# A change to a kernel

A Trainium2 kernel in Tile. Each change is traced through the code before it is run; then its result is given, and at the end why.

## The inputs

From the reference program:

~~~python
D_MODEL = 2048
BATCH = 1
SEQ = 256
DEPTH = 1
CHUNK = 64
Q_BLOCK = 128
ML_HEADS = 4
ML_DQK = 128
ML_DV = 256
ML_CONV = 4
GATE_CAP = 15.0
DA_HEADS = 8
DA_DH = 64
DA_DV = 2 * DA_DH
ROPE_DIM = DA_DH // 4
ROPE_THETA = 500000.0
ML_WIDTH = ML_HEADS * ML_DV
DA_WIDTH = DA_HEADS * DA_DV
MIX_WIDTH = ML_WIDTH + DA_WIDTH
IN_SPLITS = (ML_HEADS * ML_DQK, ML_HEADS * ML_DQK, ML_WIDTH, ML_WIDTH, ML_HEADS, ML_HEADS,
             DA_HEADS * 2 * DA_DH, DA_HEADS * 2 * DA_DH, DA_WIDTH)
N_IN = (4 * ML_HEADS * ML_DQK // 2) + 2 * ML_WIDTH + 2 * ML_HEADS + 4 * DA_HEADS * DA_DH + DA_WIDTH
D_FF = ((8 * D_MODEL + 3 * 256 - 1) // (3 * 256)) * 256
kernel_name = "hybrid_mlstm_diffattn_chunk_causal_block"
_drawn_inputs = setup_inputs
def setup_inputs(seed: int = 0) -> dict:
    key = jax.random.key(seed)
    ks = jax.random.split(key, 24)
    f32 = jnp.float32
    nrm = lambda k, shape, s: jax.random.normal(k, shape, f32) * s
    x = jax.random.normal(ks[0], (BATCH, SEQ, D_MODEL), f32)
    c = jax.random.normal(ks[1], (BATCH, D_MODEL), f32)
    offset = jax.random.randint(ks[2], (BATCH, 1), 0, 4096, dtype=jnp.int32)
    positions = offset + jnp.arange(SEQ, dtype=jnp.int32)[None, :]
    gate_b = jnp.concatenate([nrm(ks[10], (DEPTH, ML_HEADS), 0.1),
                              3.0 + nrm(ks[11], (DEPTH, ML_HEADS), 0.5)], axis=-1)
    return {
        "x": x,
        "c": c,
        "positions": positions,
        "norm1_w": 1.0 + nrm(ks[3], (DEPTH, D_MODEL), 0.02),
        "norm2_w": 1.0 + nrm(ks[4], (DEPTH, D_MODEL), 0.02),
        "w_ada": nrm(ks[5], (DEPTH, D_MODEL, 6 * D_MODEL), 0.5 * D_MODEL ** -0.5),
        "b_ada": nrm(ks[6], (DEPTH, 6 * D_MODEL), 0.02),
        "w_in": nrm(ks[7], (DEPTH, D_MODEL, N_IN), D_MODEL ** -0.5),
        "mlstm_conv_w": nrm(ks[8], (DEPTH, ML_CONV, 2 * ML_HEADS * ML_DQK), 0.5),
        "mlstm_conv_b": nrm(ks[9], (DEPTH, 2 * ML_HEADS * ML_DQK), 0.02),
        "mlstm_gate_b": gate_b,
        "mlstm_norm_w": 1.0 + nrm(ks[12], (DEPTH, ML_HEADS, ML_DV), 0.02),
        "q_norm_w": 1.0 + nrm(ks[13], (DEPTH, DA_DH), 0.02),
        "k_norm_w": 1.0 + nrm(ks[14], (DEPTH, DA_DH), 0.02),
        "lambda_q1": nrm(ks[15], (DEPTH, DA_DH), 0.1),
        "lambda_k1": nrm(ks[16], (DEPTH, DA_DH), 0.1),
        "lambda_q2": nrm(ks[17], (DEPTH, DA_DH), 0.1),
        "lambda_k2": nrm(ks[18], (DEPTH, DA_DH), 0.1),
        "subln_w": 1.0 + nrm(ks[19], (DEPTH, DA_DV), 0.02),
        "w_out": nrm(ks[20], (DEPTH, MIX_WIDTH, D_MODEL), MIX_WIDTH ** -0.5),
        "w_gate_up": nrm(ks[21], (DEPTH, D_MODEL, 2 * D_FF), D_MODEL ** -0.5),
        "w_down": nrm(ks[22], (DEPTH, D_FF, D_MODEL), D_FF ** -0.5),
    }
def setup_inputs(seed=0):
    import zlib
    import numpy as np
    out = dict(_drawn_inputs(seed))
    spreads = {}
    factors = {'norm1_w': 8.0,
     'norm2_w': 8.0,
     'mlstm_conv_b': 8.0,
     'mlstm_norm_w': 8.0,
     'q_norm_w': 8.0,
     'k_norm_w': 8.0,
     'lambda_q1': 8.0,
     'lambda_k1': 8.0,
     'lambda_q2': 8.0,
     'lambda_k2': 8.0,
     'subln_w': 8.0}
    for name, (base, spread) in spreads.items():
        noise = np.random.default_rng([zlib.crc32(name.encode()), seed]).standard_normal(out[name].shape)
        drawn = base * np.exp(spread * noise) if base else spread * noise
        out[name] = __import__('jax').numpy.asarray(drawn.astype(out[name].dtype))
    for name, factor in factors.items():
        out[name] = (out[name] * factor).astype(out[name].dtype)
    return out
~~~

## The kernel

This version passes the check below. Parts that the changes do not touch are left out, as marked.

~~~python
import math
import numpy as np
import concourse.bass as bass
import concourse.tile as tile
from concourse import mybir
from concourse.masks import make_identity
from concourse._compat import with_exitstack
F32 = mybir.dt.float32
F32R = mybir.dt.float32r
BF16 = mybir.dt.bfloat16
I32 = mybir.dt.int32
AF = mybir.ActivationFunctionType
ALU = mybir.AluOpType
AX = mybir.AxisListType
P = 128
D = 2048
NEG = -1.0e30
EPS = 1e-6
LAM0 = 0.8 - 0.6 * math.exp(-0.3 * 0)
MAGIC = 12582912.0
TP = 2.0 * math.pi
NSLAB = 31
NADA = 4
NRAW = 3
NHL = 4
HI_AHEAD = 0
VFORCE = 0.3
LO_LATE = True
AHEAD = 2
BANKS = 4
def on_pe(s, p):
    return (s == 1 and p % 3 != 2) or s == 2 or (s == 0 and p < PE0)
PE0 = 4
TICK = 2.62
DMA_COST = 3.1
VMAX = AMAX = 2.3
VADA = 1.8
DQ, DK, DV, MQ, MK, MV, MO = (0, 1), (2, 3), (4, 5), 6, 7, (8, 9), (10, 11)
EARLY = (DQ[0], DK[0], MQ, MK, DQ[1], DK[1])
LATE = (DV[0], DV[1], MV[0], MV[1], MO[0], MO[1])
FILL = 2
SWEEPS = (
    (EARLY + LATE, 0, 1), (EARLY + LATE, 1, 2), (EARLY + LATE, 2, 4), (LATE[6 - FILL:], 4, 6),
    (EARLY, 4, 8), (LATE[:6 - FILL], 4, 8), (LATE[6 - FILL:], 6, 8),
)
SQ0, SQ1 = True, False
FPAIRS = 6
FSWEEPS = ((0, 2), (2, 5), (5, 8))
_FIELDS = [
    ("n1", 16), ("n2", 16), ("bada", 96), ("cw", 32), ("cb", 8), ("gb", 16), ("mn", 8),
    ("qwr", 32), ("kwr", 32), ("qwc", 1), ("kwc", 1), ("sub", 1), ("ifq", 16), ("cc", 16), ("lam", 256),
]
OFF = {}
_o = 0
for _n, _w in _FIELDS:
    OFF[_n] = (_o, _w)
    _o += _w
NPAR = _o
def _parts(value, lsbs):
    out = []
    for lsb in lsbs:
        q = math.floor(value / 2.0 ** lsb) * 2.0 ** lsb if lsb is not None else value
        out.append(float(np.float32(q)))
        value -= q
    return out
class Work:
    def __init__(self, name, gen, after):
        self.name, self.gen, self.after = name, gen, after
        self.need = next(gen)
        self.last = -9
class Plan:
    def __init__(self):
        self.now = 0
        self.works = []
        self.done = {}
        self.free = BANKS
        self.freed = 0
        self.v = self.a = self.p = 0.0
        self.t = self.dma = 0.0
    def add(self, name, gen, after=()):
        self.works.append(Work(name, gen, after))
    def mark(self, name):
        self.done[name] = self.now
    def ok(self, name):
        return self.done.get(name, 1 << 30) < self.now
    def rel(self, n):
        self.freed += n
    def next_half(self):
        self.now += 1
        self.free += self.freed
        self.freed = 0
        t = max(TICK / 2 + self.p, self.v - AHEAD * TICK, self.a - AHEAD * TICK)
        self.t += t
        self.p = 0.0
        self.v = max(self.v - t, 0.0)
        self.a = max(self.a - t, 0.0)
    def load(self, mb):
        self.dma = max(self.dma, self.t) + mb * DMA_COST
        return self.dma + 2.0
    def needed(self, names):
        todo, out = list(names), set()
        while todo:
            n = todo.pop()
            out.add(n)
            for w in self.works:
                if w.name == n:
                    todo += [x for x in w.after if x not in out]
        return out
    def run(self, force=False, only=None):
        for w in list(self.works):
            if only is not None and w.name not in only:
                continue
            if not force and (self.v > VMAX or self.a > AMAX):
                break
            if w.last + (w.need > 0) >= self.now or w.need > self.free or not all(self.ok(x) for x in w.after):
                continue
            self.free -= w.need
            w.last = self.now
            try:
                w.need = next(w.gen)
            except StopIteration:
                self.works.remove(w)
                self.mark(w.name)
    def until(self, names, idle=lambda: None):
        n = 0
        while not all(x in self.done for x in names):
            self.next_half()
            self.run(force=True, only=self.needed(names))
            idle()
            n += 1
            assert n < 400, (names, [(w.name, w.after, w.need) for w in self.works], self.free)
@with_exitstack
def tile_block(ctx, tc, x, c, pos, par, w_ada, w_in, w_gt, w_out, w_gu, w_dn, out):
    nc = tc.nc
    cp = ctx.enter_context(tc.tile_pool(name="cp", bufs=1))
    sm = ctx.enter_context(tc.tile_pool(name="sm", bufs=2))
    wp = ctx.enter_context(tc.tile_pool(name="wp", bufs=2))
    sl = ctx.enter_context(tc.tile_pool(name="sl", bufs=NSLAB))
    psA = ctx.enter_context(tc.tile_pool(name="psA", bufs=2, space=bass.MemoryType.PSUM))
    psM = ctx.enter_context(tc.tile_pool(name="psM", bufs=BANKS, space=bass.MemoryType.PSUM))
    ctx.enter_context(tc.manual_schedule())
    plan = Plan()
    def fs(ap):
        return math.prod(ap.shape[1:])
    def tt(o, a, b, op):
        nc.vector.tensor_tensor(o, a, b, op=op)
        plan.v += fs(o) / 960 + 0.07
    def stt(o, a, s, b, op0, op1, accum=None):
        nc.vector.scalar_tensor_tensor(out=o, in0=a, scalar=s, in1=b, op0=op0, op1=op1, accum_out=accum)
        plan.v += fs(o) / 960 + 0.07
    def ts(o, a, s1, s2, op0, op1=None):
        if op1 is None:
            nc.vector.tensor_scalar(o, a, s1, None, op0=op0)
        else:
            nc.vector.tensor_scalar(o, a, s1, s2, op0=op0, op1=op1)
        plan.v += fs(o) / 1920 + 0.07
    def red(o, a, op, negate=False):
        nc.vector.tensor_reduce(o, a, axis=AX.X, op=op, negate=negate)
        plan.v += fs(a) / 960 + 0.07
    def rec(o, a):
        nc.vector.reciprocal(o, a)
        plan.v += fs(o) / 120 + 0.07
    def act(o, a, func, bias=None, scale=None, accum=None):
        kw = {}
        if bias is not None:
            kw["bias"] = bias
        if scale is not None:
            kw["scale"] = scale
        if accum is not None:
            kw["accum_out"] = accum
        nc.scalar.activation(o, a, func, **kw)
        n = sum(y is not None and not isinstance(y, float) for y in (bias, scale, accum))
        plan.a += fs(o) / 1200 + 0.07 + 0.09 * n
    def mm(o, l, r, start, stop, passes=4, **kw):
        nc.tensor.matmul(o, l, r, start=start, stop=stop, **kw)
        plan.p += passes * max(fs(r), 64) / 2400
    def tr(o, a):
        nc.tensor.transpose(o, a, ident[:])
        plan.p += 0.06
    def slab(name, dt=F32):
        return sl.tile([P, 1024], dt, name=name, tag="slab")
    def misc(name):
        return psM.tile([P, 512], F32, name=name, tag="misc")
    def const(shape, name, dt=F32):
        return cp.tile(shape, dt, name=name)
    def tok(t, i):
        return t[:, i * 512:(i + 1) * 512]
    part = const([P, NPAR - 256], "part")
    nc.sync.dma_start(part[:], par[:, :NPAR - 256])
    def par_(name):
        o, w = OFF[name]
        return part[:, o:o + w]
    posi = const([P, 2], "posi", I32)
    nc.sync.dma_start(posi[:], pos[:, :])
    crow = wp.tile([P, 2048], F32, name="crow", tag="raw", bufs=NRAW)
    nc.sync.dma_start(crow[0:1, :], c[:, :])
    xs = {}
    x_v = x.rearrange("(t p) (c n) -> c p t n", p=P, n=512)
    def load_x(cb, again=""):
        xs[cb] = slab(f"x{cb}{again}")
        nc.sync.dma_start(xs[cb].rearrange("p (t n) -> p t n", t=2), x_v[cb])
        plan.load(0.5)
    for cb in range(4):
# ... lines 204 to 249 left out
    gemv = {}
    ada_next = [0, 0]
    ada_ready = []
    def ada_dma(n=None):
        while ada_next[0] < len(items) and ada_next[0] < ada_next[1] + NADA and (n is None or n > 0):
            s, p, q = items[ada_next[0]]
            t = sl.tile([P, 1024], F32, name=f"ada{s}_{p}_{q}", tag="ada", bufs=NADA)
            nc.sync.dma_start(t[:], w_ada[s, p, q])
            ada_tiles[s, p, q] = t
            ada_ready.append(plan.load(0.5))
            ada_next[0] += 1
            n = None if n is None else n - 1
    def ada_use():
        s, p, q = items[ada_next[1]]
        t = ada_tiles.pop((s, p, q))
        if on_pe(s, p):
            if q == 0:
                assert plan.free > 0, "no bank"
                plan.free -= 1
                gemv[s, p] = misc(f"gv{s}_{p}")
            pg = gemv[s, p]
            for j in range(4):
                mm(pg[32 * j:32 * j + 32, :256], scol[:, q * 4 + j, :], t[:, j * 256:(j + 1) * 256], q == 0, q == 3,
                   passes=1.2, tile_position=(0, 32 * j))
            if q == 3:
                def finish():
                    yield 0
                    row = sm.tile([P, 256], F32, name=f"gr{s}_{p}", tag="gr", bufs=1)
                    act(row[:], pg[:, :256], AF.Copy)
                    plan.rel(1)
                    yield 1
                    pc = misc(f"gc{s}_{p}")
                    for j in range(2):
                        tr(pc[:, j * 128:(j + 1) * 128], row[:, j * 128:(j + 1) * 128])
                    yield 0
                    act(gsum[:, s, :, p * 2:p * 2 + 2],
                        pc[:, :256].rearrange("p (j a b) -> p a j b", j=2, b=32)[:, :, :, 0], AF.Copy)
                    plan.rel(1)
                w = Work(f"ada{s}_{p}", finish(), ())
                w.last = plan.now
                plan.works.insert(0, w)
        else:
            j, h = p * 2 + q // 2, q % 2
            stt(t[:], t[:], 1.0, silc[h][:], ALU.mult, ALU.mult, accum=gsum[:, s, h, j:j + 1])
            if q == 3:
                plan.mark(f"ada{s}_{p}")
        ada_next[1] += 1
    def ada_idle(vmax=VADA):
        while ada_next[1] < ada_next[0] and ada_ready[ada_next[1]] <= plan.t:
            s, p, q = items[ada_next[1]]
            if on_pe(s, p):
                if plan.p > 0.6 or (q == 0 and plan.free < 2):
                    break
            elif plan.v > vmax:
                break
            ada_use()
            ada_dma(1)
    modc = const([P, 6, 16], "modc")
    badat = par_("bada").rearrange("p (s j) -> p s j", s=6)
    def modcol(s, j0, n):
        o = modc[:, s, j0:j0 + n]
        parts = [badat[:, s, j0:j0 + n]] + [gsum[:, s, i, j0:j0 + n] for i in range(4 if on_pe(s, j0 // 2) else 2)]
        if n > 2:
            parts = [badat[:, s, j0:j0 + n]] + [gsum[:, s, i, j0:j0 + n] for i in range(4)]
        nc.gpsimd.tensor_tensor(o, parts[0], parts[1], op=ALU.add)
        for y in parts[2:]:
            nc.gpsimd.tensor_tensor(o, o, y, op=ALU.add)
        return o
    def rsqrt_first(y, b, x_):
        ts(b.bitcast(I32), x_.bitcast(I32), 1, None, ALU.logical_shift_right)
        ts(y.bitcast(I32), b.bitcast(I32), -1.0, 1597463007.0, ALU.mult, ALU.add)
    def rsqrt_newton(y, b, x_):
        for _ in range(3):
            nc.gpsimd.tensor_tensor(b, y, y, op=ALU.mult)
            nc.gpsimd.tensor_tensor(b, b, x_, op=ALU.mult)
            nc.gpsimd.tensor_scalar(b, b, -0.5, 1.5, op0=ALU.mult, op1=ALU.add)
            nc.gpsimd.tensor_tensor(y, y, b, op=ALU.mult)
    rstd = [const([P, 2], f"rstd{i}") for i in range(2)]
    def square_x(i, cb, t, on_act=True):
        x_t, total = tok(xs[cb], t), ssq[i][:, t, cb:cb + 1]
        if not on_act:
            stt(junk[:, :512], x_t, 1.0, x_t, ALU.mult, ALU.mult, accum=total)
        else:
            act(junk[:, :512], x_t, AF.Square, accum=total)
    def finish_rms(i, t=None):
        s = slice(0, 2) if t is None else slice(t, t + 1)
        red(rstd[i][:, s], ssq[i][:, s], ALU.add)
        act(rstd[i][:, s], rstd[i][:, s], AF.Sqrt, bias=epst[:, 0:1], scale=1.0 / D)
        rec(rstd[i][:, s], rstd[i][:, s])
    gcol = const([P, 2, 16], "gcol")
    hts = [{}, {}]
    def hcolumns(i, p):
        s_sh, s_sc = (0, 1) if i == 0 else (3, 4)
        sc = modcol(s_sc, p * 2, 2)
        modcol(s_sh, p * 2, 2)
        nw = par_("n1" if i == 0 else "n2")[:, p * 2:p * 2 + 2]
        g = gcol[:, i, p * 2:p * 2 + 2]
        nc.gpsimd.tensor_tensor(g, sc, nw, op=ALU.mult)
        nc.gpsimd.tensor_tensor(g, g, nw, op=ALU.add)
    def h2_columns(p):
        yield 0
        hcolumns(1, p)
        if p % 2 == 0:
            hts[1][p // 2] = (slab(f"hh1_{p // 2}", F32R), slab(f"hl1_{p // 2}", F32R))
    def make_h2T(p, k):
        kb, half = divmod(p, 2)
        yield 0
        tmp = slab(f"hx1_{p}{k}")
        xn, full = tmp[:, :256], tmp[:, 256:512].rearrange("p (j c) -> p j c", j=2)
        a = k * 512 + half * 256
        ts(xn, xs[kb][:, a:a + 256], rstd[1][:, k:k + 1], None, ALU.mult)
        yield 1
        pt = misc(f"pt1_{p}{k}")
# ... lines 363 to 369 left out
        plan.rel(1)
        hi, lo = (y.rearrange("p (a t c) -> p a t c", a=4, t=2)[:, half * 2:half * 2 + 2, k] for y in hts[1][kb])
        act(hi, full, AF.Copy)
        tt(lo, full, hi.bitcast(F32), ALU.subtract)
    def make_hT(i, p, late=False):
        kb, half = divmod(p, 2)
        s_sh, s_sc = (0, 1) if i == 0 else (3, 4)
        yield 0
        if kb not in hts[i]:
            hts[i][kb] = (slab(f"hh{i}_{kb}", F32R), slab(f"hl{i}_{kb}", F32R))
        hi, lo = hts[i][kb]
        tmp = slab(f"hx{i}_{p}")
        xn, full = tmp[:, :512], tmp[:, 512:]
        for t in range(2):
            a = t * 512 + half * 256
            act(xn[:, t * 256:(t + 1) * 256], xs[kb][:, a:a + 256], AF.Copy, scale=rstd[i][:, t:t + 1])
        if not late:
            hcolumns(i, p)
        yield 1
        pt = misc(f"pt{i}_{p}")
        for j in range(2):
            for t in range(2):
                tr(pt[:, j * 256 + t * 128:j * 256 + t * 128 + 128], xn[:, t * 256 + j * 128:t * 256 + j * 128 + 128])
        yield 0
        if late:
            hcolumns(i, p)
        for j in range(2):
            col = p * 2 + j
            act(full[:, j * 256:(j + 1) * 256], pt[:, j * 256:(j + 1) * 256], AF.Identity,
                bias=modc[:, s_sh, col:col + 1], scale=gcol[:, i, col:col + 1])
        plan.rel(1)
        q = slice(half * 512, half * 512 + 512)
        act(hi[:, q], full, AF.Copy)
        tt(lo[:, q], full, hi[:, q].bitcast(F32), ALU.subtract)
    ticks = []
    def visit(accname, first, last, acts, src, name, halves, ready=(), done=None):
        for n, (kb, h) in enumerate(halves):
            ticks.append(dict(acc=accname, start=first and n == 0, stop=last and n == len(halves) - 1,
                              act=acts, kb=kb, h=h, src=src, name=name, ready=ready,
                              done=done if n == len(halves) - 1 else None, split=None, mid=None))
    accs = {}
    wtiles = {}
    state = dict(dma=0, hl=0, hi=0, live=0)
    his = {}
    chunk_of = {}
    def group_chunks():
        i = 0
        while i < len(ticks):
            a = ticks[i]
            b = ticks[i + 1] if i + 1 < len(ticks) else None
            if b and a["name"] == b["name"] and a["kb"] == b["kb"] and a["h"] == 0 and b["h"] == 1:
                chunk_of[i], chunk_of[i + 1] = (i, 0, 2), (i, 1, 2)
                i += 2
            else:
                chunk_of[i] = (i, 0, 1)
                i += 1
    raws = {}
    raw_ready = {}
    def weights_dma(limit=None):
        while state["dma"] < len(ticks) and state["live"] < NRAW and (limit is None or limit > 0):
            i = state["dma"]
            t = ticks[i]
            n = chunk_of[i][2]
            raw = wp.tile([P, 2048], F32, name=f"r{i}", tag="raw", bufs=NRAW)
            nc.sync.dma_start(raw[:, :n * 1024], t["src"][t["kb"]][:, t["h"] * 1024:(t["h"] + n) * 1024])
            raws[i] = raw
            raw_ready[i] = plan.load(n / 2)
            state["dma"] += n
            state["live"] += 1
            limit = None if limit is None else limit - 1
    def weights_hi(i):
        while state["hi"] <= min(i + HI_AHEAD, len(ticks) - 1):
            k = state["hi"]
            first, idx, n = chunk_of[k]
            if first not in raws:
                break
            plan.t = max(plan.t, raw_ready[first] - AHEAD * TICK)
            his[k] = wp.tile([P, 1024], F32R, name=f"wh{k}", tag="hi", bufs=NHL + HI_AHEAD)
            act(his[k][:], raws[first][:, idx * 1024:(idx + 1) * 1024], AF.Copy)
            state["hi"] += 1
    def weights_lo(i):
        while state["hl"] <= min(i, len(ticks) - 1):
            k = state["hl"]
            first, idx, n = chunk_of[k]
            raw = raws[first]
            hi = his.pop(k)
            lo = wp.tile([P, 1024], F32R, name=f"wl{k}", tag="lo", bufs=NHL)
            tt(lo[:], raw[:, idx * 1024:(idx + 1) * 1024], hi[:].bitcast(F32), ALU.subtract)
            wtiles[k] = (hi, lo)
            state["hl"] += 1
            if idx == n - 1:
                state["live"] -= 1
                del raws[first]
    apart = {}
    def acc_tile(acc, k):
        if acc in apart and k == 1:
            return apart[acc][:]
        return tok(accs[acc], k)
    def product(i, j, k):
        t = ticks[i]
        acc = t["acc"]
        if acc not in accs:
            accs[acc] = psA.tile([P, 1024], F32, name=f"acc{acc}", tag="acc")
            if acc in (("wo", 3), ("dn", 3)):
                plan.free -= 1
                assert plan.free >= 0
                apart[acc] = misc(f"apart{acc}")
        ah, al = t["act"](t["kb"])
        wh, wl = wtiles[i]
        r = slice(j * 512, j * 512 + 512)
        s = slice((t["h"] * 2 + j) * 256 + k * 128, (t["h"] * 2 + j) * 256 + k * 128 + 128)
        o = acc_tile(acc, k)
        nc.tensor.matmul(o, ah[:, s], wh[:, r], start=t["start"] and j == 0, stop=False)
        nc.tensor.matmul(o, ah[:, s], wl[:, r], start=False, stop=False)
        nc.tensor.matmul(o, al[:, s], wh[:, r], start=False, stop=t["stop"] and j == 1)
    def products(i, half):
        t = ticks[i]
        if t["split"] is None:
            for k in range(2):
                product(i, half, k)
        else:
            first = i - t["split"]
            for j in range(2):
                product(first + half, j, t["split"])
        if half == 1 and t["split"] != 0:
            for n in range(i - (t["split"] or 0), i + 1):
                del wtiles[n]
    ropet = {}
    wqk = const([P, 1], "wqk")
    lam = const([P, 4], "lam")
    subc = const([P, 1], "subc")
    def small_tables():
        yield 0
        posf = const([P, 2], "posf")
        nc.vector.tensor_copy(posf[:], posi[:])
# ... lines 505 to 508 left out
        tt(ang, posf[:].unsqueeze(2).to_broadcast([P, 2, 8]), par_("ifq").rearrange("p (t f) -> p t f", t=2), ALU.mult)
        def nearest(k, src, period):
            ts(k, src, 1.0 / period, MAGIC, ALU.mult, ALU.add)
            ts(k, k, MAGIC, None, ALU.subtract)
        def less(k, value, src=None):
            stt(r0, k, -value, r0 if src is None else src, ALU.mult, ALU.add)
        pa = _parts(TP * 65536, [8, -3, -14, -25, None])
        pb = _parts(TP * 256, [0, -11, -22, None])
# ... lines 517 to 536 left out
        lim = 3.1415925
        ts(r0, r0, lim, -lim, ALU.min, ALU.max)
        yield 0
        act(sin_t, r0, AF.Sin)
# ... lines 541 to 544 left out
        for nm, field in (("q", "qwr"), ("k", "kwr")):
            w = par_(field).rearrange("p (t a f) -> p t a f", t=2, a=2)
            for tn, src in (("c", cos_t), ("s", sin_t)):
                t = const([P, 2, 16], f"rope_{nm}{tn}")
                tt(t.rearrange("p t (a f) -> p t a f", a=2), w, src.unsqueeze(2).to_broadcast([P, 2, 2, 8]), ALU.mult)
                ropet[nm + tn] = t
        yield 0
# ... lines 552 to 560 left out
        yield 0
        tt(lam[:, 2:3], lam[:, 1:2], lam[:, 0:1], ALU.subtract)
        ts(lam[:, 2:3], lam[:, 2:3], -LAM0, None, ALU.add)
        ts(subc[:], par_("sub"), 1.0 - LAM0, None, ALU.mult)
# ... lines 565 to 569 left out
    def project_done(g, p0, p1):
        def go():
            acc = accs.pop(("in", g, p0))
            if p0 == 0:
                proj[g] = slab(f"proj{g}")
                act(proj[g][:], acc[:], AF.Copy)
            else:
                tt(proj[g][:], proj[g][:], acc[:], ALU.add)
            plan.mark(f"in{g}_{p1}")
        return go
    def project_gates(p0, p1):
        yield 1
        pg = misc(f"gt{p0}")
        for kt in range(2 * p0, 2 * p1):
            hh, hl = hts[0][kt // 4]
            s = slice(kt % 4 * 256, kt % 4 * 256 + 256)
            mm(pg[0:16, 0:256], gwt[:, kt], hh[:, s], kt == 2 * p0, False, passes=1)
            mm(pg[0:16, 0:256], gwt[:, kt], hl[:, s], False, kt == 2 * p1 - 1, passes=1)
        yield 0
        if p0 == 0:
            act(gts[0:16, :], pg[0:16, 0:256], AF.Copy)
        else:
            tt(gts[0:16, :], gts[0:16, :], pg[0:16, 0:256], ALU.add)
# ... lines 593 to 597 left out
    def rope_products(nm, t):
        v = t.rearrange("p (t m d) -> p t m d", t=2, d=64)
        tmp = slab(f"rp{nm}")
        p1, p2 = (tmp[:, i * 256:(i + 1) * 256].rearrange("p (t m d) -> p t m d", t=2, m=8) for i in range(2))
        for dst, tab in ((p1, ropet[nm + "c"]), (p2, ropet[nm + "s"])):
            for k in range(2):
                tt(dst[:, k], v[:, k, :, 0:16], tab[:, k].unsqueeze(1).to_broadcast([P, 8, 16]), ALU.mult)
        tt(v[:, :, :, 0:8], p1[:, :, :, 0:8], p2[:, :, :, 8:16], ALU.subtract)
        tt(v[:, :, :, 8:16], p1[:, :, :, 8:16], p2[:, :, :, 0:8], ALU.add)
    def transposes4(pt, t, half):
        for j in range(2):
            for k in range(2):
                a = k * 512 + (half * 2 + j) * 128
                tr(pt[:, j * 256 + k * 128:j * 256 + k * 128 + 128], t[:, a:a + 128])
    def prep(nm, g):
        t = proj[(DQ if nm == "q" else DK)[g]]
        dst = (sclq if nm == "q" else rstk)[:, :, g * 8:(g + 1) * 8]
        tmp = sm.tile([P, 2, 16], F32, name=f"rs{nm}{g}", tag="rs", bufs=3)
# ... lines 616 to 640 left out
        for half in range(2):
            act(tok(o, half), pts[half][:], AF.Copy, scale=None if nm == "q" else wqk[:, 0:1])
        plan.rel(2)
    osl, aTs = {}, {}
    rs0 = [const([P, 4, 2], f"rs0_{g}") for g in range(2)]
    osq = [const([P, 4, 2], f"osq_{g}") for g in range(2)]
    def attend(h):
# ... lines 648 to 662 left out
        st = sm.tile([P, 2, 8], F32, name=f"st{h}", tag="st", bufs=4)
        for t, m, o in blocks:
            red(st[:, t, m:m + 1], o, ALU.max, negate=True)
        scale = sclq[:, :, h * 2:h * 2 + 2]
        nc.gpsimd.tensor_tensor(st[:, :, 2:4], st[:, :, 0:2], scale, op=ALU.mult)
# ... lines 668 to 687 left out
        yield 0
        if h // 2 not in aTs:
            aTs[h // 2] = slab(f"aTs{h // 2}")
        act(aTs[h // 2][:, (h % 2) * 384:(h % 2) * 384 + 384], pa[:, :384], AF.Copy)
        plan.rel(1)
    def attend_values(h):
        g, hh = divmod(h, 4)
        yield 1
        at = aTs[h // 2][:, (h % 2) * 384:(h % 2) * 384 + 384]
        if g not in osl:
            osl[g] = slab(f"o{g}")
        ov = osl[g].rearrange("p (h t d) -> p h t d", h=4, t=2)
# ... lines 700 to 706 left out
        for t in range(2):
            act(junk[:, :128], po[:, t * 128:(t + 1) * 128], AF.Square, accum=osq[g][:, hh, t:t + 1])
        act(ov[:, hh], po[:, :256].rearrange("p (t d) -> p t d", t=2), AF.Copy)
        plan.rel(1)
    def finish_attention(g):
        tmp = sm.tile([P, 3, 8], F32, name=f"of{g}", tag="of", bufs=2)
# ... lines 713 to 729 left out
        hi, lo = slab(f"odh{g}", F32R), slab(f"odl{g}", F32R)
# ... lines 731 to 796 left out
    def ml_scores(h):
# ... lines 798 to 812 left out
        L = misc(f"L{h}")
# ... lines 814 to 862 left out
    def ml_norm(g):
        h = slice(2 * g, 2 * g + 2)
        yield 0
        stt(mfx[:, h], mden[:, h], -1.0, mden[:, h], ALU.mult, ALU.max)
        tt(mfx[:, h], mfx[:, h], menm[:, h], ALU.max)
        stt(mfx[:, h], mfx[:, h], EPS, mfx[:, h], ALU.mult, ALU.mult)
        stt(mfx[:, h], mssq[:, h], 1.0 / 256, mfx[:, h], ALU.mult, ALU.add)
        rsqrt_first(mf[:, h], mfb[:, h], mfx[:, h])
        rsqrt_newton(mf[:, h], mfb[:, h], mfx[:, h])
        yield 0
        yield 0
    mn = par_("mn")
    def ml_gate(pair):
        yield 0
        act(proj[MO[pair]][:], proj[MO[pair]][:], AF.Sigmoid)
# ... lines 878 to 893 left out
        hi, lo = slab(f"mlh{pair}", F32R), slab(f"mll{pair}", F32R)
# ... lines 895 to 905 left out
    def gate_rows(s, rows, name):
        yield 0
        modcol(s, 0, 16)
        for q in range(4):
# ... lines 910 to 917 left out
            if q % 2 == 0:
                rows.append(slab(f"{name}{q // 2}"))
            act(tok(rows[q // 2], q % 2), pr[:], AF.Copy)
            plan.rel(1)
    def residual(acc, rows, cb, dst, name):
        t = slab(f"res{name}{cb}")
        r = tok(rows[cb // 2], cb % 2)
        tt(t.rearrange("p (t n) -> p t n", t=2), acc.rearrange("p (t n) -> p t n", t=2),
           r.unsqueeze(1).to_broadcast([P, 2, 512]), ALU.mult)
        tt(dst[:], t[:], xs[cb][:], ALU.add)
    def residual_half(acc, rows, cb, dst, k):
        t = slab(f"resh{cb}{k}")[:, :512]
        tt(t, acc_tile(acc, k), tok(rows[cb // 2], cb % 2), ALU.mult)
        tt(tok(dst, k), t, tok(xs[cb], k), ALU.add)
    rows1, rows2 = [], []
    def out_done(g):
        def squares():
            yield 0
            for t in range(2):
                square_x(1, g, t)
        def go():
            residual(accs.pop(("wo", g)), rows1, g, xs[g], "o")
            plan.add(f"x2_{g}", squares())
        return go
    def turn(stage, heads):
        if stage == 0:
            residual_half(("wo", 3), rows1, 3, xs[3], 0)
            square_x(1, 3, 0, SQ0)
            finish_rms(1, 0)
            for p in range(2):
                next(heads[p, 0])
        elif stage == 1:
            plan.free -= 2
            for p in range(2):
                next(heads[p, 0])
        elif stage == 2:
            residual_half(("wo", 3), rows1, 3, xs[3], 1)
            del accs["wo", 3], apart["wo", 3]
            plan.rel(1)
            next(heads[0, 0], None)
            square_x(1, 3, 1, SQ1)
            next(heads[1, 0], None)
            finish_rms(1, 1)
            for p in range(2):
                next(heads[p, 1])
        elif stage == 3:
            plan.free -= 2
            for p in range(2):
                next(heads[p, 1])
        else:
            for p in range(2):
                next(heads[p, 1], None)
            plan.mark("norm2")
    def load_sqrt():
        yield 0
        act(junk[:, 0:1], epst[:, 0:1], AF.Sqrt)
# ... lines 974 to 976 left out
    def part_done(g, p0):
        def go():
            acc = accs.pop(("gu", g, p0))
            if p0 == 0:
                fpart[g] = slab(f"fp{g}")
                act(fpart[g][:], acc[:], AF.Copy)
            else:
                tt(fpart[g][:], fpart[g][:], acc[:], ALU.add)
        return go
    def gate_done(n, p0):
        def go():
            acc = accs.pop(("gu", 2 * n, p0))
            if p0 == 0:
                fpart[2 * n] = slab(f"sg{n}")
                act(fpart[2 * n][:], acc[:], AF.Silu)
            else:
                tt(fpart[2 * n][:], fpart[2 * n][:], acc[:], ALU.add)
                act(fpart[2 * n][:], fpart[2 * n][:], AF.Silu)
        return go
    def up_done(n, p0):
        def go():
            acc = accs.pop(("gu", 2 * n + 1, p0))
            t = fpart[2 * n]
            if p0 == 0:
                tt(t[:], t[:], acc[:], ALU.mult)
            else:
                u = fpart.pop(2 * n + 1)
                tt(u[:], u[:], acc[:], ALU.add)
                tt(t[:], t[:], u[:], ALU.mult)
            plan.add(f"aT{n}", make_aT(n))
        return go
    def make_aT(n):
        t = fpart.pop(2 * n)
        yield 0
        yield 2
# ... lines 1012 to 1015 left out
        if n < 9:
            hi, lo = slab(f"aTh{n}", F32R), slab(f"aTl{n}", F32R)
        else:
            hi, lo = (sl.tile([P, 1024], F32R, name=f"aT{y}{n}", tag="ada", bufs=NADA) for y in "hl")
        for half in range(2):
            act(tok(hi, half), pts[half][:], AF.Copy)
        yield 0
        for half in range(2):
            tt(tok(lo, half), pts[half][:], tok(hi, half).bitcast(F32), ALU.subtract)
        plan.rel(2)
        aT[n] = (hi, lo)
    def down_done(g):
        def go():
            o = slab(f"out{g}")
            residual(accs.pop(("dn", g)), rows2, g, o, "d")
            nc.sync.dma_start(out_v[g], o.rearrange("p (t n) -> p t n", t=2))
        return go
    def down_half(k):
        def go():
            o = slab(f"out3_{k}")
            residual_half(("dn", 3), rows2, 3, o, k)
            nc.sync.dma_start(out_v[3][:, k], tok(o, k)[:, :])
        return go
    def split_end(fn):
        for k in range(2):
            ticks[k - 2].update(split=k, mid=fn(k), done=None)
    spans = {}
    def pairs(p0, p1):
        return [divmod(p, 2) for p in range(p0, p1)]
    def ready_each(a, i):
        for t in ticks[a:]:
            t["ready"] = (f"h{i}_{t['kb'] * 2 + t['h']}",) if i == 0 or t["kb"] else ()
    for n, (groups, p0, p1) in enumerate(SWEEPS):
        a = len(ticks)
        for g in groups:
            visit(("in", g, p0), True, True, lambda kb: hts[0][kb], w_in[g], f"in{g}", pairs(p0, p1), (), project_done(g, p0, p1))
        ready_each(a, 0)
        spans[n] = (a, len(ticks))
    a = len(ticks)
    mix = lambda kb: mixT[kb]
    whole = lambda kbs: [(kb, h) for kb in kbs for h in range(2)]
    mready = lambda kbs: [f"mix{kb}" for kb in kbs]
    for g, kbs in ((0, (2, 3)), (1, (2, 3)), (0, (0, 1)), (1, (0, 1))):
        for kb in kbs:
            visit(("wo", g), kb == 2, kb == 1, mix, w_out[g], f"wo{g}", whole((kb,)), mready((kb,)),
                  out_done(g) if kb == 1 else None)
    for g in (2, 3):
        visit(("wo", g), True, True, mix, w_out[g], f"wo{g}", whole((2, 3, 0, 1)), mready(range(4)), out_done(g))
    split_end(lambda k: None)
    ticks[-2]["ready"] = ("x2_0", "x2_1", "x2_2", "sqrt", "h1c_0", "h1c_1")
    spans["wo"] = (a, len(ticks))
    h2 = lambda kb: hts[1][kb]
    for r, (p0, p1) in enumerate(FSWEEPS):
        a = len(ticks)
        lastr = r == len(FSWEEPS) - 1
        for g in range(2 * FPAIRS):
            fn = part_done(g, p0) if not lastr else (gate_done, up_done)[g % 2](g // 2, p0)
            visit(("gu", g, p0), True, True, h2, w_gu[g], f"gu{g}", pairs(p0, p1),
                  (), fn)
        ready_each(a, 1)
        if r == 0:
            for k in range(2):
                ticks[a + k].update(split=k, ready=())
        spans[f"f{r}"] = (a, len(ticks))
    a = len(ticks)
    for g in range(2 * FPAIRS, 22):
        visit(("gu", g, 0), True, True, h2, w_gu[g], f"gu{g}", pairs(0, 8), (),
              (gate_done, up_done)[g % 2](g // 2, 0))
    spans["fr"] = (a, len(ticks))
    a = len(ticks)
    for g in range(4):
        visit(("dn", g), True, True, lambda kb: aT[kb], w_dn[g], f"dn{g}", whole(range(11)),
              (), down_done(g))
    for t in ticks[a:]:
        t["ready"] = (f"aT{t['kb']}",) + (("rows2",) if t["stop"] else ())
    split_end(down_half)
    spans["dn"] = (a, len(ticks))
    group_chunks()
    loads = []
    def load(span, n, margin):
        a, b = spans[span]
        loads.append((a, max(b - margin, a + 1), n))
    for key, n, margin in ADA_PLAN:
        load(key, n, margin)
    def due(i):
        n = 8
        for a, b, k in loads:
            n += k * min(max(i + 1 - a, 0), b - a) / (b - a)
        return min(int(n + 1e-6), len(items))
    plan.t = 3.2
    ada_dma(4)
# ... lines 1107 to 1111 left out
    h0 = make_hT(0, 0, late=True)
    plan.free -= 1
    for n in range(4):
        ada_use()
        ada_dma(1)
        if n < 3:
            next(h0)
    nc.sync.dma_start(gw, w_gt[:, :])
    nc.sync.dma_start(lamt, par[:, NPAR - 256:])
    weights_dma(1)
    for n in range(4):
# ... lines 1123 to 1125 left out
        plan.run(force=True)
    weights_dma(1)
    while "ada0_0" not in plan.done:
        plan.next_half()
        plan.run(force=True)
    next(h0, None)
    plan.mark("h0_0")
    gw3 = gw.rearrange("p (k g) -> p k g", g=8)
    act(gwt[:, :, 0:8], gw3, AF.Copy)
    tt(gwt[:, :, 8:16], gw3, gwt[:, :, 0:8].bitcast(F32), ALU.subtract)
    plan.t = 21.0
    plan.v = plan.a = 3.0
    for p in range(1, 8):
        plan.add(f"h0_{p}", make_hT(0, p), [f"ada1_{p}", f"ada0_{p}"])
    for p0, p1 in ((0, 1), (1, 2), (2, 4), (4, 8)):
        plan.add(f"gates{p0}", project_gates(p0, p1), [f"h0_{p}" for p in range(p0, p1)])
    plan.add("tables", small_tables())
    plan.add("gates", gates(), ["gates4"])
    fin = lambda g: [f"in{g}_8"]
    def add_prep(g):
        plan.add(f"q{g}", Lazy(prep, "q", g), fin(DQ[g]) + ["tables"])
        plan.add(f"k{g}", Lazy(prep, "k", g), fin(DK[g]) + ["tables"])
    def add_heads(g):
        for h in range(4 * g, 4 * g + 4):
            plan.add(f"at{h}", attend(h), [f"q{g}", f"k{g}"])
            plan.add(f"av{h}", attend_values(h), [f"at{h}"] + fin(DV[g]))
        plan.add(f"mix{2 + g}", finish_attention(g), [f"av{h}" for h in range(4 * g, 4 * g + 4)])
    def add_cells(g):
        for h in (2 * g, 2 * g + 1):
            plan.add(f"ms{h}", ml_scores(h), ["gates", "conv0", "conv1"])
            plan.add(f"mv{h}", ml_values(h), [f"ms{h}"] + fin(MV[g]))
        plan.add(f"mnorm{g}", ml_norm(g), [f"mv{h}" for h in (2 * g, 2 * g + 1)])
    add_prep(0)
    add_heads(0)
    plan.add("conv0", Lazy(conv, 0), fin(MQ))
    plan.add("conv1", Lazy(conv, 1), fin(MK))
    add_prep(1)
    add_cells(0)
    add_heads(1)
    add_cells(1)
    for g in range(2):
        plan.add(f"mg{g}", ml_gate(g), fin(MO[g]) + [f"at{h}" for h in range(8)] + [f"ms{h}" for h in range(4)])
        plan.add(f"mix{g}", ml_out(g), [f"mnorm{g}", f"mg{g}"])
    plan.add("rows1", gate_rows(2, rows1, "g1r"), [f"ada2_{p}" for p in range(8)])
    plan.add("sqrt", load_sqrt(), ["x2_2"])
    for p in range(2):
        plan.add(f"h1c_{p}", h2_columns(p), [f"ada4_{p}", f"ada3_{p}"])
    for p in range(2, 8):
        plan.add(f"h1_{p}", make_hT(1, p), [f"ada4_{p}", f"ada3_{p}", "norm2"])
    plan.add("rows2", gate_rows(5, rows2, "g2r"), [f"ada5_{p}" for p in range(8)] + ["aT10"])
    pending = []
    turning = spans["wo"][1]
    heads = {(p, k): make_h2T(p, k) for p in range(2) for k in range(2)}
    for g in heads.values():
        next(g)
    for i, t in enumerate(ticks):
        plan.next_half()
        if i == turning + 1:
            turn(4, heads)
        for fn in pending:
            fn()
        pending = []
        if i in (turning - 1, turning):
            turn((i - turning + 1) * 2, heads)
        weights_hi(i + AHEAD)
        weights_lo(i + (AHEAD if i == 0 or not LO_LATE or t["split"] is not None else AHEAD - 1))
        weights_dma()
        while ada_next[1] < due(i):
            ada_use()
            ada_dma(1)
        ada_dma()
        if i == spans["wo"][0]:
            for cb in range(4):
                load_x(cb, "r")
        plan.run()
        if t["split"] is None:
            ada_idle()
        need = list(t["ready"])
        if t["done"] and t["acc"][0] == "wo":
            need.append("rows1")
        plan.until(need, lambda: ada_idle(VFORCE))
        products(i, 0)
        plan.next_half()
        if i == turning - 2:
            weights_hi(turning + 1)
            weights_lo(turning + 1)
        elif t["split"] is None:
            weights_lo(i + AHEAD)
            plan.run()
            ada_idle()
        products(i, 1)
        if i in (turning - 1, turning):
            turn((i - turning + 1) * 2 + 1, heads)
        pending += [fn for fn in (t["done"], t["mid"]) if fn]
    for fn in pending:
        fn()
    assert not plan.works, [w.name for w in plan.works]
class Lazy:
    def __init__(self, fn, *args):
        self.fn, self.args, self.gen, self.asked = fn, args, None, False
    def __next__(self):
        if not self.asked:
            self.asked = True
            return 0
        if self.gen is None:
            self.gen = self.fn(*self.args)
        return next(self.gen)
ADA_PLAN = ((0, 12, 3), (1, 16, 4), (2, 24, 3), (3, 4, 0), (4, 8, 0), (5, 8, 0), ("wo", 16, 22), ("f0", 24, 5), ("f1", 32, 5), ("f2", 32, 8))
def _layout(a):
    f = {k: np.asarray(v) for k, v in a.items()}
    x = f["x"].reshape(256, D)
    c = f["c"].reshape(1, D)
    pos = f["positions"].reshape(2, P).T
    wa = f["w_ada"].reshape(D, 6, D)
    w_ada = np.empty((6, 8, 4, P, 1024), wa.dtype)
    for i in range(6):
        rows = wa[:, i].reshape(4, 4, P, 8, 256).transpose(3, 0, 2, 1, 4).reshape(8, 4, P, 1024)
        cols = wa[:, i].reshape(2, 1024, 16, P).transpose(2, 0, 3, 1).reshape(8, 4, P, 1024)
        for p in range(8):
            w_ada[i, p] = rows[p] if on_pe(i, p) else cols[p]
    def chunks(w):
        k, n = w.shape
        return w.reshape(k // 512, 4, P, n // 512, 512).transpose(3, 0, 2, 1, 4).reshape(n // 512, k // 512, P, 2048)
    wi = f["w_in"].reshape(D, 6152)
    cols = {"mq": (0, 512), "mk": (512, 512), "mv": (1024, 1024), "mo": (2048, 1024), "g": (3072, 8),
            "dq": (3080, 1024), "dk": (4104, 1024), "dv": (5128, 1024)}
    take = lambda n: wi[:, cols[n][0]:cols[n][0] + cols[n][1]]
    w_in = chunks(np.concatenate([take(n) for n in ("dq", "dk", "dv", "mq", "mk", "mv", "mo")], axis=1))
    w_gt = take("g").reshape(16, P, 8).transpose(1, 0, 2).reshape(P, 128)
    w_out = chunks(f["w_out"].reshape(D, D))
# ... lines 1256 to 1259 left out
    def put(name, v):
        o, w = OFF[name]
        par[:, o:o + w] = v
# ... lines 1263 to 1267 left out
    put("gb", np.tile(f["mlstm_gate_b"].reshape(1, 8), (1, 2)))
    put("mn", f["mlstm_norm_w"].reshape(8, P).T)
    for nm in ("q", "k"):
        w = f[nm + "_norm_w"].reshape(64)
        put(nm + "wr", np.tile(w[:16], 2)[None])
        put(nm + "wc", np.tile(w, 2)[:, None])
# ... lines 1274 to 1277 left out
    put("ifq", np.tile(inv, 2)[None])
    return [("x", x), ("c", c), ("pos", pos), ("par", par), ("w_ada", w_ada), ("w_in", w_in), ("w_gt", w_gt),
            ("w_out", w_out), ("w_gu", w_gu), ("w_dn", w_dn)]
def kernel(**inputs):
# ... lines 1282 to 1285 left out
    for name, a in _layout(inputs):
        a = np.ascontiguousarray(a)
        arrays[f"in_{name}_dram"] = a
        args.append(nc.dram_tensor(f"in_{name}_dram", a.shape, mybir.dt.from_np(a.dtype), kind="ExternalInput").ap())
    args.append(nc.dram_tensor("out_0_dram", (256, D), F32, kind="ExternalOutput").ap())
    with tile.TileContext(nc) as tc:
        tile_block(tc, *args)
    r = _run(nc, [arrays], core_ids=[0])
    return r.results[0]["out_0_dram"].reshape(1, 256, D)
~~~

## The check

Each version is built for the chip and then run in the instruction-level simulator with its race detector on. The run must end, and the outputs must be finite and agree with the reference within bounds. A version can fail by a data race, a semaphore race, a deadlock, NaN or inf, wrong values, a read of memory that it has not written, or a refusal by the build. The simulator fills memory that was never written with NaN and refuses most reads of bytes that still belong to an earlier tile. Tile gives a tile its slot at its first write; tiles of one tag take their slots in the order in which the code first writes them, while other ready work may be reordered; a deadlock over slots is found when the kernel is built.

## Change 1, to the kernel above

~~~diff
--- before.py
+++ after.py
@@ -19,13 +19,13 @@
 LAM0 = 0.8 - 0.6 * math.exp(-0.3 * 0)
 MAGIC = 12582912.0
 TP = 2.0 * math.pi
-NSLAB = 31
+NSLAB = 29
 NADA = 4
 NRAW = 3
-NHL = 4
-HI_AHEAD = 0
+NHI = 3
+NLO = 2
+SINGLES = 4
 VFORCE = 0.3
-LO_LATE = True
 AHEAD = 2
 BANKS = 4
 def on_pe(s, p):
@@ -411,55 +411,54 @@
     wtiles = {}
     state = dict(dma=0, hl=0, hi=0, live=0)
     his = {}
-    chunk_of = {}
+    chunk_of, whole_of = {}, {}
     def group_chunks():
+        natural = lambda i: (i + 1 < len(ticks) and all(ticks[i][y] == ticks[i + 1][y] for y in ("name", "kb"))
+                             and (ticks[i]["h"], ticks[i + 1]["h"]) == (0, 1))
         i = 0
         while i < len(ticks):
-            a = ticks[i]
-            b = ticks[i + 1] if i + 1 < len(ticks) else None
-            if b and a["name"] == b["name"] and a["kb"] == b["kb"] and a["h"] == 0 and b["h"] == 1:
-                chunk_of[i], chunk_of[i + 1] = (i, 0, 2), (i, 1, 2)
-                i += 2
-            else:
-                chunk_of[i] = (i, 0, 1)
-                i += 1
+            n = 2 if natural(i) or (i >= SINGLES and i + 1 < len(ticks) and not natural(i + 1)) else 1
+            for y in range(n):
+                chunk_of[i + y] = (i, y, n)
+            whole_of[i] = natural(i)
+            i += n
     raws = {}
     raw_ready = {}
     def weights_dma(limit=None):
         while state["dma"] < len(ticks) and state["live"] < NRAW and (limit is None or limit > 0):
             i = state["dma"]
-            t = ticks[i]
             n = chunk_of[i][2]
             raw = wp.tile([P, 2048], F32, name=f"r{i}", tag="raw", bufs=NRAW)
-            nc.sync.dma_start(raw[:, :n * 1024], t["src"][t["kb"]][:, t["h"] * 1024:(t["h"] + n) * 1024])
+            for y in range(1 if whole_of[i] else n):
+                t = ticks[i + y]
+                w = 2048 if whole_of[i] else 1024
+                nc.sync.dma_start(raw[:, y * 1024:y * 1024 + w], t["src"][t["kb"]][:, t["h"] * 1024:t["h"] * 1024 + w])
             raws[i] = raw
             raw_ready[i] = plan.load(n / 2)
             state["dma"] += n
             state["live"] += 1
             limit = None if limit is None else limit - 1
     def weights_hi(i):
-        while state["hi"] <= min(i + HI_AHEAD, len(ticks) - 1):
+        while state["hi"] <= min(i, len(ticks) - 1):
             k = state["hi"]
-            first, idx, n = chunk_of[k]
-            if first not in raws:
+            n = chunk_of[k][2]
+            if k not in raws:
                 break
-            plan.t = max(plan.t, raw_ready[first] - AHEAD * TICK)
-            his[k] = wp.tile([P, 1024], F32R, name=f"wh{k}", tag="hi", bufs=NHL + HI_AHEAD)
-            act(his[k][:], raws[first][:, idx * 1024:(idx + 1) * 1024], AF.Copy)
-            state["hi"] += 1
+            plan.t = max(plan.t, raw_ready[k] - AHEAD * TICK)
+            his[k] = wp.tile([P, 2048], F32R, name=f"wh{k}", tag="hi", bufs=NHI)
+            act(his[k][:, :n * 1024], raws[k][:, :n * 1024], AF.Copy)
+            state["hi"] += n
     def weights_lo(i):
-        while state["hl"] <= min(i, len(ticks) - 1):
+        while state["hl"] <= min(i, state["hi"] - 1):
             k = state["hl"]
-            first, idx, n = chunk_of[k]
-            raw = raws[first]
-            hi = his.pop(k)
-            lo = wp.tile([P, 1024], F32R, name=f"wl{k}", tag="lo", bufs=NHL)
-            tt(lo[:], raw[:, idx * 1024:(idx + 1) * 1024], hi[:].bitcast(F32), ALU.subtract)
-            wtiles[k] = (hi, lo)
-            state["hl"] += 1
-            if idx == n - 1:
-                state["live"] -= 1
-                del raws[first]
+            n = chunk_of[k][2]
+            raw, hi = raws.pop(k), his.pop(k)
+            lo = wp.tile([P, 2048], F32R, name=f"wl{k}", tag="lo", bufs=NLO)
+            tt(lo[:, :n * 1024], raw[:, :n * 1024], hi[:, :n * 1024].bitcast(F32), ALU.subtract)
+            for y in range(n):
+                wtiles[k + y] = (hi[:, y * 1024:(y + 1) * 1024], lo[:, y * 1024:(y + 1) * 1024])
+            state["hl"] += n
+            state["live"] -= 1
     apart = {}
     def acc_tile(acc, k):
         if acc in apart and k == 1:
@@ -1187,9 +1186,9 @@
         pending = []
         if i in (turning - 1, turning):
             turn((i - turning + 1) * 2, heads)
-        weights_hi(i + AHEAD)
-        weights_lo(i + (AHEAD if i == 0 or not LO_LATE or t["split"] is not None else AHEAD - 1))
         weights_dma()
+        weights_hi(i + AHEAD + 1)
+        weights_lo(i + AHEAD)
         while ada_next[1] < due(i):
             ada_use()
             ada_dma(1)
@@ -1210,7 +1209,6 @@
             weights_hi(turning + 1)
             weights_lo(turning + 1)
         elif t["split"] is None:
-            weights_lo(i + AHEAD)
             plan.run()
             ada_idle()
         products(i, 1)
~~~

### Trace

**Step 1. The hunks.**
- Constants: `NSLAB` 31 to 29. `NHL`, `HI_AHEAD` and `LO_LATE` go. `NHI = 3`, `NLO = 2` and `SINGLES = 4` come.
- `group_chunks`: from tick 4 on, two unrelated neighbouring ticks may form one chunk. `whole_of` marks the natural pairs.
- `weights_dma`: one DMA of 2048 columns for a natural pair, otherwise one DMA of 1024 columns per tick. Tag `raw`, 3 slots.
- `weights_hi`, `weights_lo`: one `[P, 2048]` tile per chunk. Tag `hi` has 3 slots, tag `lo` 2. `wtiles` now holds slices.
- Main loop: `weights_dma()` comes first, then `weights_hi(i + AHEAD + 1)`, then `weights_lo(i + AHEAD)`. The mid-tick `weights_lo(i + AHEAD)` is removed.

**Step 2. Space.** Per partition, `hi` goes from 4 × 4 KiB to 3 × 8 KiB, which is +8 KiB. `lo` goes from 4 × 4 KiB to 2 × 8 KiB, which is 0. `slab` loses 2 × 4 KiB, which is −8 KiB. The net is 0, so no refusal for space follows. Whether 29 slabs cover the peak depends on left-out lines (`attend`, `conv`, `ml_scores` and others), so that stays open.

**Step 3. Chunk table by hand.** Ticks 0–23 come from the two one-pair sweeps: twelve with h=0, then twelve with h=1, adjacent names always different.
- Ticks 0, 1, 2, 3 fail `natural(i)` and are below `SINGLES`, so they are four one-tick chunks.
- Tick 4 has `natural(5)` false, so (4,5) is a chunk, and so on to (22,23). Natural pairs start at 24.
- Sweep `f1` starts at tick 152, with pairs (1,0), (1,1), (2,0) per group. Its chunks are (152,153), 154, (155,156), 157, and so on.
- Its last tick, 187, joins 188, since `natural(188)` is false. `whole_of[187]` is false, so each half gets its own DMA from its own `src`.

The indices are right at both ends.

**Step 4. Are the bytes behind `wtiles` the right ones?** Chunk (4,5) loads tick 4 into columns 0–1023 and tick 5 into 1024–2047. `wtiles[k + y]` takes the same ranges from `hi` and `lo`. `product` then slices `wh[:, r]` within 1024 columns. Every column read has been written with `n * 1024` columns. A single chunk reads only its first 1024. This closes on `for y in range(n): wtiles[k + y] = ...`. The matmul operands remain F32R slices in SBUF, element aligned.

**Step 5. Is `raws` popped too early?** `weights_lo` pops the raw tile after its `hi` copy has been written into the program, then writes the `lo` subtraction, and `live` falls by one after that. The next `weights_dma` comes later in the code, so a raw slot is requested only after its last reader is issued. The bound `state["hi"] - 1` keeps `lo` behind `hi`. No missing key appears.

**Step 6. Steady natural pairs, slots of `hi` and `lo`.** Take i even at the start of chunk i. `weights_lo(i + 2)` writes chunk i+2, leaving chunks i and i+2 live: 2 of 2. At i+1, `weights_hi(i + 4)` writes chunk i+4, so i, i+2 and i+4 are live: 3 of 3. At i+2, chunk i's products have been issued. The counts fit exactly, with no spare.

**Step 7. Turn.** Ticks 126 and 127 share chunk 126, held until after 127's products. At 126 the `hi` chunks are 126 and 128; at 127 chunk 130 makes three. The `lo` chunks are 126 and 128, and 130 is written only at tick 128. That fits.

**Step 8. First trips. Do the single chunks fit two `lo` slots?** The left-out prologue lines around the two `weights_dma(1)` calls may load more, but the opening `weights_dma()` of tick 0 fills `live` to 3 in any case, so chunks 0, 1 and 2 are available by then. Then `weights_hi(3)` reaches at least 2, and `weights_lo(2)` runs `while state["hl"] <= min(2, state["hi"] - 1)`, so `wl0`, `wl1` and `wl2` have all been written before `products(0, 0)`.
- With `bufs=NLO` = 2, `wl2` needs the slot of `wl0`.
- `wl0` is read by the matmuls of `products(0, 0)` and `products(0, 1)`, both later in the code.

So the first write of `wl2` waits for readers that stand after it. The earlier code had four slots and never asked for a fourth successor before a release.

**Step 9. Tick 1, on ScalarE too.** At tick 1 `weights_hi(4)` must write chunk 3 and then chunk (4,5). Chunk 3 takes the slot of chunk 0, already used. Chunk 4 takes the slot of chunk 1, whose products come later in tick 1. `weights_lo(3)` likewise asks for `wl1`'s slot before `products(1, 0)`. Both ScalarE and VectorE now wait for matmuls of the same tick. The Trainium skill's PSUM page states that these two queues are strict FIFO, so the work of `plan.run()` issued afterwards is held behind those waits.

**Step 10. Can it be released by letting PE run ahead?** At tick 0 alone, the matmuls need `wl0`, the h0 tiles and PSUM, all written before `wl2`, so a scheduler free to run later PE work could pass. At tick 1 it is harder. PE must first do work issued between the waits and `products(1, 1)`. A transpose there may take a `misc` bank whose evacuation by `act` sits behind the blocked `hi` copy; `plan.rel` returns a bank at the next half. That would close a cycle. The kernel also runs under `tc.manual_schedule()`, with the author keeping every other tag released before reuse, through `plan.free`, `live` and `ada_next`. That an out-of-order release is accepted is nowhere shown.

**Step 11. Later recurrence.** In `f1`, tick 153 calls `weights_lo(155)`. Chunks (152,153) and 154 hold both `lo` slots, and 155 needs the slot of 152, whose tick 153 products follow. Tick 153 also requires `h1_3`, whose `tt(lo[:, q], ...)` would queue on VectorE behind the stuck write if `plan.until` emits it then. The pattern repeats through `f1` and `f2`, so it is not only a start-up case.

**Step 12. Weighing.** Data placement, space and the turn all close. The `lo` tag is oversubscribed, with three chunks against two slots, at ticks 0, 1, 2 and repeatedly from 153, each time waiting on matmuls later in the code; `hi` is short at tick 1. Under a manual order this is a wait on slots that cannot be released, expected to be met first at `wl2` and found by the build. The remaining doubt is whether the builder lets PE run past the stuck write.

Verdict before the run: it deadlocks (chance of passing: 13 in 100).

### Result

The version deadlocked.

~~~text
DeadlockException: Deadlock detected!
Tile aTl8_6987 (needed by I-6996, InstTensorTensor from kernel.py::146) is waiting for a slot of tag 'slab' of pool 'sl' (bufs=29); all of that tag's slots are held by aTh0_5609, aTh1_5727, aTh2_5845, aTh3_5963, aTh4_6081, aTh5_6209, aTh6_6464, aTh7_6725, aTh8_6986, aTl0_5610, aTl1_5728, aTl2_5846, aTl3_5964, aTl4_6082, aTl5_6210, aTl6_6465, aTl7_6726, hh1_0_3081, hh1_1_4308, hh1_2_4328, hh1_3_4461, hl1_0_3082, hl1_1_4309, hl1_2_4329, hl1_3_4462, x0r_3285, x1r_3287, x2r_3289, x3r_3291.
Tile r284_7034 (needed by I-7035, InstDMACopy from kernel.py::435) is waiting for a slot of tag 'raw' of pool 'wp' (bufs=3); all of that tag's slots are held by r278_6926, r280_6958, r282_7004.
If the tiles on a line above must be live at the same time, raise bufs= for their tag or give some of them another tag.
  line 1289, in kernel: with tile.TileContext(nc) as tc:
~~~

## Trying a fix

The first line of the message says that `aTl8` finds all 29 `slab` slots held: nine `aTh`, eight `aTl`, eight `hh1`/`hl1` and four `x0r` to `x3r`. None can go: the `fr` products still read `hh1`/`hl1`, and `dn` needs the rest. With `aTl8` that is 30, and `sg9`, written by `gate_done` while h2 is still read, makes 31; `aT9` and `aT10` use `ada`. `NSLAB = 29` set it off. The second line, `r284` against three `raw` slots, follows from the stall. A repair owes two slabs, 8 KiB per partition, without growing the total. One `raw` slot is exactly that, and two raw chunks still reach `weights_hi(i + AHEAD + 1)`. Taking a `hi` slot instead would make ScalarE wait more often on later matmuls.

~~~diff
--- before.py
+++ after.py
@@ -20,7 +20,7 @@
 MAGIC = 12582912.0
 TP = 2.0 * math.pi
-NSLAB = 29
+NSLAB = 31
 NADA = 4
-NRAW = 3
+NRAW = 2
 NHI = 3
 NLO = 2
~~~

The count closes at 31 of 31, and space is unchanged: 8 KiB more for `slab`, 8 less for `raw`. At each tick `lo` already covers i+1, so two further chunks reach i+3; at tick 0 chunks 0 and 1 suffice. The risks are `crow` or a left-out `raw` tile holding a slot in the prologue, shifted `plan.t` decisions about banks, and the `lo` waits, which the build had passed up to `aTl8`. Passing is likely. Chance of passing: 77 in 100.

The patched version passed the check.

The run confirms 31 slabs and two `raw` slots together, though neither changed line was tested alone, and the patched version was not run on a chip. The patch cures the fault and keeps the change; it gives up one raw chunk in flight. The forecast's "At each tick `lo` already covers i+1" is false at ticks 0 and 1, where it covers nothing and tick 1. So "two raw chunks still reach `weights_hi(i + AHEAD + 1)`" is false there too: the copies reach tick 1 and tick 3, where the call asks for ticks 3 and 4, and the loop breaks off without harm. Its `raw` risk guessed at left-out lines. Dropping an `hi` slot was untried.

## Why change 1 failed

The deciding rule is the message's own: a tile needs a free slot of its tag, and a tile with a reader still to come keeps its slot. Before the change, `NSLAB = 31` covered this peak with nothing spare, under the same `make_aT` lines. The `raw` wait likely follows because the `wl` subtractions that would free those slots stand behind the stuck `tt(tok(lo, half), ...)` on VectorE.

On a chip. The build stops while the instructions are being ordered, so no program exists and nothing reaches a chip.

The trace in hindsight. The verdict of a deadlock was right, but by a wrong cause: steps 8 to 12 blame `lo`, with `hi` beside it, while the message names `slab` and `raw`.

Step 2 is false in "depends on left-out lines": the printed lines alone give at least 30 live slabs against 29.

Step 12 is false in "Data placement, space and the turn all close" as far as space includes the slab count. It is also false in "expected to be met first at `wl2`" and in "a wait on slots that cannot be released": the failed build itself got as far as `aTl8`, and its message names neither `lo` nor `hi`. The patched version keeps `NLO = 2` and `NHI = 3` and passes, but with two `raw` slots it writes `wl2` only at tick 1, so it does not repeat the wait at tick 0.

Step 10 is false in "keeping every other tag released before reuse": `plan.free`, `live` and `ada_next` count no slabs. Its cycle through a `misc` bank was a guess that the failed build settles against, since that build got past tick 1. The counted tightness at `wl2` and tick 153 is real, but those waits are met by matmuls that go ahead on PE.

To carry over. When a change lowers the `bufs` of a shared tag, add up the tiles that must be live together at each late phase, here residual inputs, activations still read and results kept for the next product, before calling the peak unknown.
